# Reordered operand room and an earlier operand fetch at the mixer-to-FFN hand-over, with a reworked final-norm tail

A Trainium2 kernel in Tile, reviewed for correctness before it was run.

## The reference

~~~python
import jax, jax.numpy as jnp
from jax import lax
import numpy as np
D_MODEL = 1024
BATCH = 1
SEQ = 2048
DEPTH = 1
CHUNK = 64
EPS = 1e-6
HEAD_DV = 64
MIX_W = D_MODEL
RET_W = MIX_W // 4
GLA_W = MIX_W // 4
HG_W = MIX_W - RET_W - GLA_W
RET_HEADS = RET_W // HEAD_DV
HG_HEADS = HG_W // HEAD_DV
GLA_HEADS = GLA_W // HEAD_DV
RET_DK = 64
HG_DK = 64
GLA_DK = HEAD_DV // 2
RET_KW = RET_HEADS * RET_DK
HG_FD = HG_HEADS * HG_DK
GLA_KW = GLA_HEADS * GLA_DK
GLA_RANK = 16
GLA_GATE_NORM = 16.0
ROPE_BASE = 10000.0
D_FF = 256 * ((8 * D_MODEL // 3 + 255) // 256)
CONV_W = 3
IN_SIZES = (RET_KW, RET_KW, RET_W, RET_W,
            HG_FD, HG_FD, HG_W, HG_W,
            GLA_KW, GLA_KW, GLA_W, GLA_W, GLA_RANK)
N_IN = sum(IN_SIZES)
kernel_name = "hybrid_ret_hgrn2_gla_convffn_adaln"
def rms_norm(x):
    xf = x.astype(jnp.float32)
    return (xf * lax.rsqrt(jnp.mean(xf * xf, axis=-1, keepdims=True) + EPS)).astype(x.dtype)
def split_heads(t, h):
    b, s, _ = t.shape
    return t.reshape(b, s, h, -1).transpose(0, 2, 1, 3)
def merge_heads(t):
    b, h, s, d = t.shape
    return t.transpose(0, 2, 1, 3).reshape(b, s, h * d)
def rotary(t, pos):
    d = t.shape[-1]
    inv = ROPE_BASE ** (-jnp.arange(0, d, 2, dtype=jnp.float32) / d)
    ang = pos.astype(jnp.float32)[:, None] * inv[None, :]
    cos, sin = jnp.cos(ang).astype(t.dtype), jnp.sin(ang).astype(t.dtype)
    t1, t2 = t[..., : d // 2], t[..., d // 2:]
    return jnp.concatenate([t1 * cos - t2 * sin, t1 * sin + t2 * cos], axis=-1)
def retention_chunkwise(q, k, v, log_gamma):
    out_dtype = v.dtype
    q, k, v = (a.astype(jnp.float32) for a in (q, k, v))
    b, h, t, dk = q.shape
    dv = v.shape[-1]
    n = t // CHUNK
    qc = q.reshape(b, h, n, CHUNK, dk)
    kc = k.reshape(b, h, n, CHUNK, dk)
    vc = v.reshape(b, h, n, CHUNK, dv)
    idx = jnp.arange(CHUNK, dtype=jnp.float32)
    lg = log_gamma[:, None]
    rel = idx[:, None] - idx[None, :]
    decay = jnp.where(rel >= 0, jnp.exp(lg[..., None] * jnp.maximum(rel, 0.0)), 0.0)
    scores = jnp.einsum('bhnid,bhnjd->bhnij', qc, kc) * decay[None, :, None]
    o_intra = jnp.einsum('bhnij,bhnje->bhnie', scores, vc)
    k_dec = jnp.exp(lg * (CHUNK - 1 - idx))
    u = jnp.einsum('bhnjd,bhnje->bhnde', kc * k_dec[None, :, None, :, None], vc)
    chunk_decay = jnp.exp(log_gamma * CHUNK)[None, :, None, None]
    def step(s, u_n):
        return chunk_decay * s + u_n, s
    _, s_prev = lax.scan(step, jnp.zeros((b, h, dk, dv), jnp.float32), jnp.moveaxis(u, 2, 0))
    s_prev = jnp.moveaxis(s_prev, 0, 2)
    q_dec = jnp.exp(lg * (idx + 1.0))
    o_inter = jnp.einsum('bhnid,bhnde->bhnie', qc * q_dec[None, :, None, :, None], s_prev)
    return (o_intra + o_inter).reshape(b, h, t, dv).astype(out_dtype)
def gated_state_chunkwise(q, k, v, log_f):
    out_dtype = v.dtype
    q, k, v, log_f = (a.astype(jnp.float32) for a in (q, k, v, log_f))
    b, h, t, dk = q.shape
    dv = v.shape[-1]
    n = t // CHUNK
    def to_chunks(a):
        return jnp.moveaxis(a.reshape(b, h, n, CHUNK, a.shape[-1]), 2, 0)
    causal = jnp.tril(jnp.ones((CHUNK, CHUNK), dtype=bool))[:, :, None]
    def step(s, inp):
        qn, kn, vn, gn = inp
        cum = jnp.cumsum(gn, axis=2)
        rel = jnp.where(causal, cum[:, :, :, None, :] - cum[:, :, None, :, :], -jnp.inf)
        attn = jnp.einsum('bhid,bhjd,bhijd->bhij', qn, kn, jnp.exp(rel))
        o = jnp.einsum('bhij,bhje->bhie', attn, vn) + jnp.einsum('bhid,bhde->bhie', qn * jnp.exp(cum), s)
        last = cum[:, :, -1:, :]
        s_new = jnp.exp(last[:, :, 0, :])[..., None] * s + jnp.einsum('bhjd,bhje->bhde', kn * jnp.exp(last - cum), vn)
        return s_new, o
    _, o = lax.scan(step, jnp.zeros((b, h, dk, dv), jnp.float32),
                    (to_chunks(q), to_chunks(k), to_chunks(v), to_chunks(log_f)))
    return jnp.moveaxis(o, 0, 2).reshape(b, h, t, dv).astype(out_dtype)
def token_mixer(h, w_in, w_gla_up, b_gla, lb, head_gain, w_out, pos):
    proj = h @ w_in
    offs = np.cumsum(np.array(IN_SIZES))[:-1].tolist()
    (rq, rk, rv, rg, hq, hf, hi, hg, aq, ak, av, ag, alow) = jnp.split(proj, offs, axis=-1)
    log_gamma = jnp.log1p(-(2.0 ** (-5.0 - jnp.arange(RET_HEADS, dtype=jnp.float32))))
    q_r = rotary(split_heads(rq, RET_HEADS), pos)
    k_r = rotary(split_heads(rk, RET_HEADS), pos) * (RET_DK ** -0.5)
    o_r = retention_chunkwise(q_r, k_r, split_heads(rv, RET_HEADS), log_gamma)
    o_r = merge_heads(rms_norm(o_r)) * jax.nn.silu(rg)
    z = split_heads(hf, HG_HEADS).astype(jnp.float32)
    lbh = lb.reshape(HG_HEADS, HG_DK)[None, :, None, :]
    log_f = jnp.logaddexp(jnp.log1p(-lbh) + jax.nn.log_sigmoid(z), jnp.log(lbh))
    key_h = (1.0 - lbh) * jax.nn.sigmoid(-z)
    o_h = gated_state_chunkwise(jax.nn.silu(split_heads(hq, HG_HEADS)), key_h,
                                split_heads(hi, HG_HEADS), log_f)
    o_h = merge_heads(rms_norm(o_h)) * jax.nn.silu(hg)
    g_log = jax.nn.log_sigmoid((alow @ w_gla_up + b_gla).astype(jnp.float32)) / GLA_GATE_NORM
    o_a = gated_state_chunkwise(split_heads(aq, GLA_HEADS),
                                split_heads(ak, GLA_HEADS) * (GLA_DK ** -0.5),
                                split_heads(av, GLA_HEADS), split_heads(g_log, GLA_HEADS))
    o_a = merge_heads(rms_norm(o_a)) * jax.nn.silu(ag)
    o = jnp.concatenate([o_r, o_h.astype(o_r.dtype), o_a.astype(o_r.dtype)], axis=-1) * head_gain
    return o @ w_out
def conv_ffn(h, w_up, conv_w, conv_b, w_down):
    u = h @ w_up
    u = lax.conv_general_dilated(u, conv_w.reshape(CONV_W, 1, 2 * D_FF), window_strides=(1,),
                                 padding=[(CONV_W - 1, 0)], dimension_numbers=('NWC', 'WIO', 'NWC'),
                                 feature_group_count=2 * D_FF) + conv_b
    val, gate = jnp.split(u, 2, axis=-1)
    return (jax.nn.silu(gate) * val) @ w_down
def setup_inputs(seed: int = 0) -> dict:
    key = jax.random.key(seed)
    ks = jax.random.split(key, 15)
    f32 = jnp.float32
    def nrm(k, shape, s):
        return jax.random.normal(k, shape, f32) * s
    return {
        "x": nrm(ks[0], (BATCH, SEQ, D_MODEL), 1.0),
        "c": nrm(ks[1], (BATCH, D_MODEL), 1.0),
        "w_in": nrm(ks[2], (DEPTH, D_MODEL, N_IN), D_MODEL ** -0.5),
        "w_gla_up": nrm(ks[3], (DEPTH, GLA_RANK, GLA_KW), GLA_RANK ** -0.5),
        "b_gla": nrm(ks[4], (DEPTH, GLA_KW), 0.01),
        "lb_logits": nrm(ks[5], (DEPTH, HG_FD), 0.5),
        "head_gain": 1.0 + nrm(ks[6], (DEPTH, MIX_W), 0.02),
        "w_out": nrm(ks[7], (DEPTH, MIX_W, D_MODEL), MIX_W ** -0.5),
        "w_ada": nrm(ks[8], (DEPTH, D_MODEL, 6 * D_MODEL), 0.5 * D_MODEL ** -0.5),
        "b_ada": nrm(ks[9], (DEPTH, 6 * D_MODEL), 0.01),
        "w_up": nrm(ks[10], (DEPTH, D_MODEL, 2 * D_FF), D_MODEL ** -0.5),
        "conv_w": nrm(ks[11], (DEPTH, CONV_W, 2 * D_FF), CONV_W ** -0.5),
        "conv_b": nrm(ks[12], (DEPTH, 2 * D_FF), 0.01),
        "w_down": nrm(ks[13], (DEPTH, D_FF, D_MODEL), D_FF ** -0.5),
        "final_gain": 1.0 + nrm(ks[14], (D_MODEL,), 0.02),
    }
def reference(x, c, w_in, w_gla_up, b_gla, lb_logits, head_gain, w_out, w_ada, b_ada,
              w_up, conv_w, conv_b, w_down, final_gain):
    pos = jnp.arange(x.shape[1], dtype=jnp.int32)
    lb_all = jnp.cumsum(jax.nn.softmax(lb_logits.astype(jnp.float32), axis=0), axis=0)
    lb_all = lb_all - lb_all[0:1]
    c_act = jax.nn.silu(c)
    for l in range(DEPTH):
        mod = (c_act @ w_ada[l] + b_ada[l])[:, None, :]
        sh1, sc1, g1, sh2, sc2, g2 = jnp.split(mod, 6, axis=-1)
        h = rms_norm(x) * (1.0 + sc1) + sh1
        x = x + g1 * token_mixer(h, w_in[l], w_gla_up[l], b_gla[l], lb_all[l], head_gain[l], w_out[l], pos)
        h = rms_norm(x) * (1.0 + sc2) + sh2
        x = x + g2 * conv_ffn(h, w_up[l], conv_w[l], conv_b[l], w_down[l])
    return rms_norm(x) * final_gain
_drawn_inputs = setup_inputs
def setup_inputs(seed=0):
    import zlib
    import numpy as np
    out = dict(_drawn_inputs(seed))
    spreads = {}
    factors = {'b_gla': 25.135,
     'head_gain': 71.122,
     'b_ada': 4.607,
     'conv_b': 106.994,
     'final_gain': 22.307}
    for name, (base, spread) in spreads.items():
        noise = np.random.default_rng([zlib.crc32(name.encode()), seed]).standard_normal(out[name].shape)
        drawn = base * np.exp(spread * noise) if base else spread * noise
        out[name] = __import__('jax').numpy.asarray(drawn.astype(out[name].dtype))
    for name, factor in factors.items():
        out[name] = (out[name] * factor).astype(out[name].dtype)
    return out
~~~

## The kernel before

This version passed the check below.

Parts that the change does not touch are left out, as marked.

~~~python
import heapq
import math
from collections import deque
from contextlib import ExitStack
import concourse.bass as bass
import concourse.tile as tile
from concourse import mybir
from concourse._compat import with_exitstack
F32 = mybir.dt.float32
F32R = mybir.dt.float32r
I32 = mybir.dt.int32
U32 = mybir.dt.uint32
AF = mybir.ActivationFunctionType
ALU = mybir.AluOpType
PSUM = bass.MemoryType.PSUM
P = 128
D = 1024
SEQ = 2048
KD = D // P
TB = 512
NB = SEQ // TB
NCH = TB // P
NCHUNK = SEQ // P
NS = NCH + 1
NTE, NTL = 6, 2
DFF = 2816
NF = DFF // P
EPS = 1e-6
FCH = [2] * 11
NSB = 2
SB = 2 * TB
ORDER = [("h", 0), ("h", 1), ("g", 0), ("h", 2), ("h", 3), ("r", 0), ("r", 1)]
KTILES = [t for kind, u in ORDER for t in {"h": [2 + u], "g": [6, 7], "r": [u]}[kind]]
V_BADA, V_BGLA, V_LB, V_HG, V_CW, V_CB, V_FG, NV = 0, 48, 49, 53, 61, 193, 237, 245
C_ID, C_CAUS, C_QD, C_KD, C_GC, C_ONE, C_SELH, C_SELG, NC_ = 0, 128, 256, 260, 264, 266, 267, 269, 273
M_2, M_4, M_8, M_16, M_PAIR, NM = 0, 32, 48, 56, 60, 188
M_AT = {2: M_2, 4: M_4, 8: M_8, 16: M_16}
MAGIC = float(0x5F3759DF)
NA4 = 8
NRAW = 2
HOT = 600
CHAIN = 400
M512, M256, MF = 0.227, 0.12, 0.224
LEVEL_GAP, PAIR_GAP = (3.2, 4.8), 4.0
POST_GAP, LAST_GAP = 16.0, 12.0
JOB_RATE = 1.8
class Clock:
    def __init__(self):
        self.t, self.n, self.due, self.line, self.busy = 0.0, 0, [], [], False
    def at(self, us, fn):
        heapq.heappush(self.due, (self.t + us, self.n, fn))
        self.n += 1
# ... lines 53 to 80 left out
def trunk(ctx, tc, xT, vecs, cvec, cst, rope, msk, wada, win, walow, wgla, wout, wup, wdown, out):
    nc = tc.nc
    pc = ctx.enter_context(tc.tile_pool(name="const", bufs=1))
    pdr = ctx.enter_context(tc.tile_pool(name="scratch", bufs=1, space=bass.MemoryType.DRAM))
    sb = lambda n, b: ctx.enter_context(tc.tile_pool(name=n, bufs=b))
# ... lines 86 to 91 left out
    pu = mix.enter_context(tc.tile_pool(name="unit", bufs=2))
    p1 = mix.enter_context(tc.tile_pool(name="const1", bufs=1))
    pp = ctx.enter_context(tc.tile_pool(name="ps", bufs=1, space=PSUM))
    clock = Clock()
    adv = clock.adv
    def acc_ps(name):
        return pp.tile([P, 512], F32, tag="acc", name=name, bufs=4)
    def lev_ps(name):
        return pp.tile([P, 512], F32, tag="lev", name=name, bufs=2)
    early_ps = acc_ps
    def late_ps(name):
        return pp.tile([P, 512], F32, tag="late", name=name, bufs=2)
    def tmp(name, shape=(P, 512)):
        return pt.tile(list(shape), F32, tag="te", name=name, bufs=NTE)
    def late(name):
        return pt.tile([P, 512], F32, tag="tl", name=name, bufs=NTL)
    def small(name, n=8):
        return pc.tile([P, n], F32, tag="sm", name=name, bufs=8)
    V, S, G, T = nc.vector, nc.scalar, nc.gpsimd, nc.tensor
    vec = pc.tile([P, NV], F32, tag="vec", name="vec")
    nc.sync.dma_start(vec[:], vecs)
    c_all = pc.tile([P, NC_], F32, tag="cst", name="c_all")
    m_all = p1.tile([P, NM], U32, tag="msk", name="m_all")
# ... lines 115 to 125 left out
    oml = p1.tile([P, 4], F32, tag="oml", name="oml")
    lb = p1.tile([P, 4], F32, tag="lb", name="lb")
# ... lines 128 to 136 left out
    c_act = pa.tile([P, D], F32, tag="a4k", name="c_act")
    craw = pa.tile([P, D], F32, tag="a4k", name="craw")
# ... lines 139 to 141 left out
    mod = pc.tile([P, 48], F32, tag="mod", name="mod")
# ... lines 143 to 145 left out
    def ada_load(m, early):
        if early:
            raw = pa.tile([P, D], F32, tag="a4k", name=f"wada{m}")
        else:
            raw = px.tile([P, D], F32, tag="xy", name=f"wada{m}", bufs=4)
# ... lines 151 to 159 left out
    def keep(key, t):
        kept[key] = pdr.tile([P, 1024], F32, tag=f"kept{key}", name=f"kept{key}")
# ... lines 162 to 179 left out
    def piece(src, name, key, ahead=50):
        with tc.high_priority(offset=ahead):
            hi = pw.tile([P, 1024], F32R, tag="whi", name="h" + name)
            lo = pw.tile([P, 1024], F32R, tag="wlo", name="l" + name)
            raw = pw.tile([P, 1024], F32, tag="wraw", name="r" + name, bufs=NRAW)
# ... lines 185 to 193 left out
        return hi, lo
    def split3(ps, lhs, rhs, first, last, more=False):
        T.matmul(ps, lhs[0], rhs[0], start=first, stop=False, skip_group_check=more)
        T.matmul(ps, lhs[0], rhs[1], start=False, stop=False, skip_group_check=more)
        T.matmul(ps, lhs[1], rhs[0], start=False, stop=last, skip_group_check=more)
    h = [None] * KD
    HALVES = [slice(0, TB // 2), slice(TB // 2, TB)]
    ready = {}
    def cf_gemm(name, i, parts=(slice(0, TB),)):
        if name in ready:
            return ready.pop(name)
# ... lines 205 to 229 left out
    def tf512(name, i, step=2):
        pss = [acc_ps(f"ps{name}_{c}") for c in range(NCH)]
        for q4 in range(4):
            half, sub = q4 // 2, q4 % 2
            src = win[i + half:i + half + step + 1:step][:, :, sub * 512:(sub + 1) * 512].rearrange("a p n -> p a n")
            with tc.high_priority(offset=50):
                raw = pw.tile([P, 2, 512], F32, tag="wraw", name=f"r{name}_{q4}", bufs=NRAW)
                nc.sync.dma_start(raw[:], src)
                hi = pw.tile([P, 2, 512], F32R, tag="whi", name=f"h{name}_{q4}")
                lo = pw.tile([P, 2, 512], F32R, tag="wlo", name=f"l{name}_{q4}")
# ... lines 240 to 261 left out
        return pss
    def rstd(acc, name, bc, then, bank=None, gap=4.5):
        bank = bank or late_ps
        def first():
            p = bank("ss" + name)
            for c in range(NCH):
# ... lines 268 to 280 left out
        return first
    def sumsq(acc, x, k, name, sl=slice(0, TB), first=None):
        if k == 0 if first is None else first:
            S.activation(acc[:, sl], x[:, sl], AF.Square)
# ... lines 285 to 288 left out
    def new_acc(name):
        return px.tile([P, TB], F32, tag="ssacc", name="sa" + name, bufs=1)
    def scaled(t, bc, k):
        V.scalar_tensor_tensor(t, t, SC1[:, k:k + 1], bc, op0=ALU.mult, op1=ALU.mult)
    def high(t, k, name):
        h[k] = ph.tile([P, 2, TB], F32R, tag="h", name=f"ha{name}{k}", bufs=8)
# ... lines 295 to 300 left out
    def x_tile(name, k):
        if k % 2 == 0:
            pair[0] = px.tile([P, SB], F32, tag="xy", name=name, bufs=4)
        return pair[0][:, (k % 2) * TB:(k % 2 + 1) * TB]
    pair = [None]
    def new_bc1(b):
        return px.tile([P, TB], F32, tag="bc1", name=f"bc1_{b}", bufs=1)
    def startup():
# ... lines 309 to 313 left out
        def weight(name, i, extra=False):
            raw = pw.tile([P, 1024], F32, tag="wraw", name="r" + name, bufs=NRAW)
            nc.sync.dma_start(raw[:], win[i])
            if extra:
                t = [pa.tile([P, 1024], F32R, tag="a4k", name=n + name) for n in "hl"]
            else:
                t = [pw.tile([P, 1024], F32R, tag="w" + n, name=n[0] + name) for n in ("hi", "lo")]
# ... lines 321 to 428 left out
    def new_qbd(name, rows):
        q = p1.tile([P, 2, TB], F32, tag="qbd", name="qb" + name, bufs=3)
# ... lines 431 to 435 left out
    states = [p1.tile([P, NS, P], F32, tag=f"S{i}", name=f"S{i}") for i in range(7)]
    for st in states:
        G.memset(st[:], 0.0)
    def tok_tiles(name):
        return (pu.tile([P, NCH, P], F32, tag="v", name="v" + name, bufs=4),
                pu.tile([P, NCH, P], F32, tag="sg", name="sg" + name, bufs=4))
    def tok_evac(vsg, pss):
        v, sg = vsg
        for j, ps in enumerate(pss):
# ... lines 445 to 448 left out
            V.tensor_tensor(sg[:, c2, :], sg[:, c2, :], p3[:, :, P:256], op=ALU.mult)
    def tok_evac4(vsg, pss, at):
        v, sg = vsg
        for c, ps in enumerate(pss):
# ... lines 453 to 467 left out
    def transposed(b, pos, o, name):
# ... lines 469 to 471 left out
        oT = pa.tile([P, 2, TB], F32R, tag="a4k", name="oT" + name)
# ... lines 473 to 487 left out
    LEVELS = [2, 4, 8, 16, 32, 64]
    EOFF = {4: 256, 8: 384, 16: 448, 32: 480, 64: 496, 128: 504}
# ... lines 490 to 509 left out
    def gated(name, b, ui, pos, kq, decay, subs, xy):
# ... lines 511 to 514 left out
        dots = pu.tile([P, NCH * nh, 2], F32, tag="dots", name="dot" + name, bufs=3)
# ... lines 516 to 520 left out
        with tc.high_priority(offset=CHAIN):
# ... lines 522 to 524 left out
            for i, _ in enumerate(subs):
                at = pa.tile([P, 8 * P], F32, tag="a4k", name=f"at{name}_{i}")
# ... lines 527 to 567 left out
        kT = pu.tile([P, NCH, P], F32, tag="kT", name="kT" + name, bufs=1)
# ... lines 569 to 595 left out
        for i, ((q, rows, v, sg), at) in enumerate(zip(subs, attns)):
            if i:
                yield 2.2
            o = pu.tile([P, NCH, P], F32, tag="o", name=f"o{name}_{i}")
# ... lines 600 to 611 left out
    def unit_h(b, u, pos, between=None):
        nm = f"h{b}_{u}"
        kq = pu.tile([P, TB], F32, tag="k", name="k" + nm, bufs=3)
        f = pu.tile([P, TB], F32, tag="f", name="f" + nm, bufs=3)
        e = pu.tile([P, TB], F32, tag="e", name="e" + nm)
# ... lines 617 to 646 left out
    alow = p1.tile([P, KD, 32], F32R, tag="alow", name="alow")
    gup = p1.tile([P, P], F32, tag="gup", name="gup")
    def gla_weights():
        raw = pt.tile([P, KD, 16], F32, tag="te", name="alraw", bufs=NTE)
# ... lines 651 to 656 left out
    def unit_g(b, pos):
        nm = f"g{b}"
        kq = pu.tile([P, TB], F32, tag="k", name="k" + nm, bufs=3)
        f = pu.tile([P, TB], F32, tag="f", name="f" + nm, bufs=3)
        e = pu.tile([P, TB], F32, tag="e", name="e" + nm)
# ... lines 662 to 683 left out
        V.scalar_tensor_tensor(t[:], z[:], 0.0, t[:], op0=ALU.min, op1=ALU.subtract)
        S.activation(f[:], t[:], AF.Exp, scale=1.0 / 16)
        xy = near(qs, kq, f, nm)
        decay = decays(f, e)
        subs = []
        for i in range(2):
# ... lines 690 to 693 left out
            subs.append((q, rows, *tok_tiles(f"{nm}_{i}")))
        clock.chain(gated(nm, b, 4, pos, kq, decay, subs, xy), 14.0)
        pss = tf512(f"vg{nm}", 18)
        for i in range(2):
# ... lines 698 to 700 left out
    def unit_r(b, r, pos):
        nm = f"r{b}_{r}"
        if r == 0:
            rots[b] = pu.tile([P, NCH, 2, 32], F32, tag="rope", name="rope" + nm, bufs=1)
            nc.sync.dma_start(rots[b][:], rope[b])
        cos, sin = (rots[b][:, :, i, :] for i in range(2))
        kk = pu.tile([P, NCH, P], F32, tag="e", name="kk" + nm)
        kc = pu.tile([P, TB], F32, tag="k", name="kc" + nm, bufs=3)
# ... lines 709 to 715 left out
        tok_evac4(vsg, pss, 256)
        s4 = sin.unsqueeze(2).to_broadcast([P, NCH, 2, 32])
        for x, y in zip(a, bb):
            x8 = x[:].rearrange("p (c g n) -> p c g n", c=NCH, n=32)
# ... lines 720 to 722 left out
            V.tensor_tensor(y4[:, :, :, 1, :], x4[:, :, :, 0, :], s4, op=ALU.mult)
            V.tensor_tensor(x8, x8, cos.unsqueeze(2).to_broadcast([P, NCH, 4, 32]), op=ALU.mult)
            V.tensor_tensor(x4[:, :, :, 0, :], x4[:, :, :, 0, :], y4[:, :, :, 0, :], op=ALU.subtract)
            V.tensor_tensor(x4[:, :, :, 1, :], x4[:, :, :, 1, :], y4[:, :, :, 1, :], op=ALU.add)
        kd = c_all[:, C_KD + 2 * r:C_KD + 2 * r + 2]
        V.tensor_tensor(kk[:].rearrange("p c (h n) -> p c h n", n=64),
                        a[1][:].rearrange("p (c h n) -> p c h n", c=NCH, n=64),
                        kd.unsqueeze(1).unsqueeze(3).to_broadcast([P, NCH, 2, 64]), op=ALU.mult)
        clock.chain(retention(nm, b, r, pos, a[0], kk, kc, q, vsg), 11.0)
    def retention(nm, b, r, pos, a, kk, kc, q, vsg):
        v, sg = vsg
# ... lines 734 to 740 left out
        qn = pu.tile([P, TB], F32, tag="f", name="qn" + nm, bufs=3)
        with tc.high_priority(offset=CHAIN):
            S.copy(kc[:], kps[:])
            S.copy(q[0:64, 0, :], qps[0:64, :])
            S.copy(q[64:128, 1, :], qps[64:128, :])
            S.activation(qn[:], qps[:], AF.Copy, scale=gc)
        ps = late_ps("u" + nm)
        nk = NCH if b < NB - 1 else NCH - 1
        for c in range(nk):
            T.matmul(ps[:, c * P:(c + 1) * P], kk[:, c, :], v[:, c, :], start=True, stop=True)
        with tc.high_priority(offset=CHAIN):
            for c in range(nk):
                dst = Sst[:, (b * NCH + c + 1) % NS, :]
                src = Sst[:, (b * NCH + c) % NS, :]
                for hh in range(2):
                    r0 = 64 * hh
# ... lines 757 to 760 left out
                    else:
                        V.scalar_tensor_tensor(d, src[r0:r0 + 64, r0:r0 + 64], gc[r0:r0 + 64, :], u,
                                               op0=ALU.mult, op1=ALU.add)
        adv(12 * MF)
        yield 3.5
        at = pa.tile([P, 8 * P], F32, tag="a4k", name="at" + nm)
        for j in range(NCH // 2):
            ps = lev_ps(f"sc{nm}_{j}")
            for cc in range(2):
                c = 2 * j + cc
                T.matmul(ps[:, cc * 256:(cc + 1) * 256].rearrange("p (h n) -> p h n", h=2),
                         kc[:, c * P:(c + 1) * P], q[:, :, c * P:(c + 1) * P], start=True, stop=True)
            with tc.high_priority(offset=CHAIN):
                V.tensor_tensor(at[:, j * 512:(j + 1) * 512].rearrange("p (a n) -> p a n", n=P),
                                ps[:].rearrange("p (a n) -> p a n", n=P),
                                causal.unsqueeze(1).to_broadcast([P, 4, P]), op=ALU.mult)
        adv(8 * MF)
        yield 3.0
        ps = attn_out(nm, b, at, v, qn, Sst)
        o = pu.tile([P, NCH, P], F32, tag="o", name="o" + nm)
        qd = c_all[:, C_QD + 2 * r:C_QD + 2 * r + 2]
        with tc.high_priority(offset=CHAIN):
            V.tensor_tensor(o[:].rearrange("p c (h e) -> p c h e", e=64),
                            ps[:].rearrange("p (c h e) -> p c h e", h=2, e=64),
                            qd.unsqueeze(1).unsqueeze(3).to_broadcast([P, NCH, 2, 64]), op=ALU.mult)
            post(o, sg, nm)
        adv(12 * MF)
# ... lines 788 to 792 left out
    x1d = {(b, m): pdr.tile([P, TB], F32, tag=f"x1d{b}_{m}", name=f"x1d{b}_{m}") for b in range(NB) for m in range(KD)}
    h2d = {(b, m): pdr.tile([P, TB], F32, tag=f"h2d{b}_{m}", name=f"h2d{b}_{m}") for b in range(NB) for m in range(KD)}
    gs = {(s, i, k): pdr.tile([P, TB], F32, tag=f"gs{s}_{i}_{k}", name=f"gs{s}_{i}_{k}")
          for s in range(NSB) for i in range(1, 8) for k in range(NF // 2)}
    sums = {}
    def new_sums(key):
        n = f"sums{key[0]}{key[1]}"
        sums[key] = pdr.tile([P, 4, 512], F32, tag=n, name=n)
        return sums[key]
    def weight_sums_load(kind, n):
        src = wdown if kind == "d" else wup
        ts = [px.tile([P, SB], F32, tag="xy", name=f"ws{kind}{n}_{i}", bufs=4) for i in range(2)]
        for i, t in enumerate(ts):
            nc.sync.dma_start(t[:], src[2 * n + i])
        return kind, n, *ts
    def weight_sums(kind, n, t1, t2):
# ... lines 809 to 819 left out
    def out_step(ps, wp, m, k, op):
        ws = slice(k * 256 + (m % 2) * P, k * 256 + (m % 2) * P + P)
        split3(ps[:], (wp[0][:, ws], wp[1][:, ws]), (op[:, 0, :], op[:, 1, :]), k == 0, k == 3)
        adv(3 * M512)
    def out_begin(b):
        wp, pss = out_piece(b, 1, 0), []
        for m in range(2):
            pss.append(acc_ps(f"y{b}_1_{m}"))
            for k in range(3):
                out_step(pss[m], wp, m, k, oTs[b][4 + k])
        return wp, pss
    def out_half(b, half, acc=None, after_pieces=None, begun=None):
        ops = [oTs[b][4 * half + k] for k in range(4)]
        for i in range(4):
# ... lines 834 to 836 left out
            for m in (2 * i, 2 * i + 1):
# ... lines 838 to 846 left out
                if half == 1:
                    with tc.high_priority(offset=HOT):
                        sumsq(acc, x1[m], m, f"n2_{b}_")
    def out_finish(b, after_pieces=None, begun=None):
        acc = new_acc(f"n2_{b}")
        out_half(b, 1, acc, after_pieces, begun)
        rows = list(x1)
        bc = px.tile([P, TB], F32, tag="bc2", name=f"bc2_{b}", bufs=1)
# ... lines 855 to 863 left out
        def row(xt, m):
            x, t = xt
            V.scalar_tensor_tensor(t, x, SC2[:, m:m + 1], bc[:], op0=ALU.mult, op1=ALU.mult)
            S.activation(t, t, AF.Identity, bias=SH2[:, m:m + 1])
            nc.sync.dma_start(h2d[b, m][:], t)
            if m == KD - 1:
                done.add(("n2", b))
        def then():
            if b == NB - 1:
                with tc.high_priority(offset=-100):
# ... lines 874 to 876 left out
            for m in range(KD):
                jobs.append((0.75, lambda m=m: row_load(m), lambda xt, m=m: row(xt, m)))
        clock.at(5.0, rstd(acc, f"n2_{b}", bc[:], then, gap=9.5))
    nth = {"w4": 0}
    def take(ring, places):
        nth[ring] += 1
        return places[(nth[ring] - 1) % len(places)]
    def hc_tile(name):
        pool, tag, bufs, whole = hc_room.pop(0)
        if whole:
            t = (pool or pg).tile([P, 2, 512], F32R, tag=tag, name=name, bufs=bufs)
            return t[:, 0, :], t[:, 1, :]
        hi, lo = (pool.tile([P, 512], F32R, tag=tag, name=n + name, bufs=bufs) for n in "hl")
        return hi[:], lo[:]
    def w4_tile(name):
        tag, bufs = take("w4", W4)
        return pw.tile([P, 1024], F32R, tag=tag, name=name, bufs=bufs)
    R_H, R_HC, R_A4 = [(ph, "h", 8, True)] * 8, [(None, "hc", 8, True)] * 8, [(pa, "a4k", NA4, True)] * NA4
    R_T = [(pt, "te", NTE, False)] * 3 + [(pt, "tl", NTL, False)]
    hc_room = R_H + R_HC + R_T + R_A4
    W4 = [("whi", 3)] * 3 + [("wlo", 3)] * 3 + [("wraw", NRAW)] * 2
    def split(src, hi, lo):
        S.copy(hi, src)
        V.tensor_tensor(lo, src, hi, op=ALU.subtract)
        return hi, lo
    def low_inputs(s, tile):
        B = {}
        for i in (1, 2):
            for k in range(4):
# ... lines 906 to 908 left out
        return B
    def up_op(A, s, f, i, src):
        t = w4_tile(f"A{s}_{f}_{i}")
        A[i] = split(src, t[:, 0:512], t[:, 512:1024])
    def product(ps, A, B, i, first):
        for k in range(4):
            sl = slice(k * P, (k + 1) * P)
            split3(ps[:], (A[i][0][:, sl], A[i][1][:, sl]), B[i, k],
                   first and k == 0, k == 3, not first)
            adv(3 * M512)
    made = {}
    def early_sums_load(k):
        ts = [px.tile([P, SB], F32, tag="xy", name=f"es{k}_{i}", bufs=4) for i in range(2)]
# ... lines 922 to 925 left out
    def early_sums(k, t1, t2):
# ... lines 927 to 931 left out
        for ij, t in (((5, 7), t1), ((4, 6), t2)):
            d = pdr.tile([P, SB], F32, tag=f"made{ij[0]}_{k}", name=f"made{ij[0]}_{k}")
            nc.sync.dma_start(d[:], t[:])
            for n, i in enumerate(ij):
                made[i, k] = d[:, n * TB:(n + 1) * TB]
    def fetch_made(B, i, tile):
        for k in range(4):
            t = tile(f"hm0_{i}_{k}")
            nc.gpsimd.dma_start(t[:], made[i, k])
            B[i, k] = split(t[:], *hc_tile(f"B0_{i}_{k}"))
    oTs = [[None] * KD for _ in range(NB)]
    mk = {"h": unit_h, "g": lambda b, u, pos: unit_g(b, pos), "r": unit_r}
    PE, DVE, ACT, SP = (getattr(mybir.EngineType, n) for n in ("PE", "DVE", "Activation", "SP"))
    ctx.enter_context(tc.manual_schedule(engines={PE}))
# ... lines 946 to 959 left out
    def take_sums(n):
        for _ in range(min(n, len(sum_jobs))):
            w = sum_jobs.pop(0)
            jobs.append((2.7, lambda w=w: weight_sums_load(*w), lambda r: weight_sums(*r)))
    for b in range(NB):
        pos = 0
        for i, (kind, u) in enumerate(ORDER):
# ... lines 967 to 976 left out
            if (b, i) == (NB - 1, 3):
                take_sums(3)
                for k in range(4):
                    jobs.append((2.7, lambda k=k: early_sums_load(k), lambda r: early_sums(*r)))
            if kind == "h" and u == 1 and b:
                def between():
                    clock.until(lambda: None not in oTs[b - 1])
                    if b == 1:
                        cond_jobs(range(32, 40))
# ... lines 986 to 996 left out
        else:
            B = low_inputs(0, tmp)
        clock.until(lambda: None not in oTs[b][:4])
        out_half(b, 0)
    with tc.high_priority(offset=300):
        rv0 = pw.tile([P, 1024], F32, tag="wraw", name="rv0_0", bufs=NRAW)
        nc.sync.dma_start(rv0[:], wup[0])
        A = {}
        up_op(A, 0, 0, 1, rv0[:, 0:512])
        up_op(A, 0, 0, 2, rv0[:, 512:1024])
    begun = late_ps("X0_0"), lev_ps("Y0_0")
    for i, ps in zip((1, 2), begun):
        product(ps, A, B, i, True)
    clock.until(lambda: None not in oTs[NB - 1][:KD - 1])
    out_begun = out_begin(NB - 1)
    clock.until(lambda: None not in oTs[NB - 1])
    mix.close()
    pg = ctx.enter_context(tc.tile_pool(name="gemm", bufs=1, reuse_waits="tile"))
    halos = []
    def halo(t):
        if not halos:
            halos.append(pg.tile([P, 2 * NF + 4, 2], F32, tag="halo", name="halo"))
        return halos[0][:, t, :]
    def t2k(name):
        return pg.tile([P, 512], F32, tag="t2k", name=name, bufs=4)
    def t2s(name):
        return pg.tile([P, 512], F32, tag="t2s", name=name, bufs=2)
    def t2m(name):
        return pg.tile([P, 512], F32, tag="t2m", name=name, bufs=3)
    def raw_half(src, name):
        t = pg.tile([P, 512], F32, tag="graw", name=name, bufs=4)
        nc.sync.dma_start(t[:], src)
        return t[:]
    def up_op_in(B, i, k, src):
        B[i, k] = split(src[:], *hc_tile(f"B1_{i}_{k}"))
    def up_inputs(B):
        def raw(t, k, why):
            x = t2m(f"hr1_{t}_{k}{why}")
            nc.sync.dma_start(x[:], h2d[2 + t, k][:])
            return x
        op = lambda i, k, src: up_op_in(B, i, k, src)
        for i in (1, 2):
            for k in range(4):
# ... lines 1040 to 1053 left out
    def up_inputs_rest(B):
        for k in range(4):
            t2, b21 = t2k(f"hr1_t2_{k}"), t2k(f"hr1_b21_{k}")
            nc.sync.dma_start(t2[:], t2d[k][:])
            nc.sync.dma_start(b21[:], h2d[2, k + 4][:])
            V.tensor_tensor(b21[:], b21[:], t2[:], op=ALU.subtract)
            up_op_in(B, 4, k, b21)
        for k in range(4):
            b22 = t2k(f"hr1_b22_{k}")
            nc.sync.dma_start(b22[:], h2d[3, k + 4][:])
            up_op_in(B, 3, k, b22)
    t2d = [pdr.tile([P, TB], F32, tag=f"t2d{k}", name=f"t2d{k}") for k in range(4)]
    def up_weights(s, f, A=None):
        nm = f"{s}_{f}"
        op = lambda i, src: up_op(A, s, f, i, src)
        half = lambda n, j: raw_half(wup[2 * f + n][:, 512 * j:512 * j + 512], f"r{n}{j}_{nm}")
        if A is None:
            A = {}
# ... lines 1072 to 1075 left out
        if ("u", f) in sums:
            for i, (t, j) in zip((6, 5, 7, 4, 3), ((s2, 2), (s1, 1), (s3, 0), (None, 1), (s4, 3))):
                if t is None:
                    op(4, half(1, 1))
                else:
# ... lines 1081 to 1097 left out
    def conv(s, u, t, y):
        cw = vec[:, V_CW + 3 * t:V_CW + 3 * t + 3]
        S.activation(y[:], u[:, 2:SB + 2], AF.Identity, bias=vec[:, V_CB + t:V_CB + t + 1], scale=cw[:, 2:3])
        V.scalar_tensor_tensor(y[:], u[:, 1:SB + 1], cw[:, 1:2], y[:], op0=ALU.mult, op1=ALU.add)
        V.scalar_tensor_tensor(y[:], u[:, 0:SB], cw[:, 0:1], y[:], op0=ALU.mult, op1=ALU.add)
# ... lines 1103 to 1105 left out
    def up_second(st):
        s, f, A, B, X, Z, u2, uv, ug = st
        nm = f"{s}_{f}"
        product(X, A, B, 4, False)
        with tc.high_priority(offset=HOT):
            S.copy(ug[:, 2:514], X[:])
        product(Z, A, B, 3, False)
        with tc.high_priority(offset=HOT):
            V.tensor_tensor(uv[:, 514:SB + 2], Z[:], u2[:], op=ALU.add)
        yv = px.tile([P, SB], F32, tag="xy", name="yv" + nm, bufs=4)
        conv(s, uv, f, yv)
        yg = px.tile([P, SB], F32, tag="xy", name="yg" + nm, bufs=4)
# ... lines 1118 to 1134 left out
    def up_first(s, f, A, B, before, begun=None):
        nm = f"{s}_{f}"
        X, Y = begun or (acc_ps("X" + nm), lev_ps("Y" + nm))
        Z = acc_ps("Z" + nm)
        uv, ug = (pg.tile([P, SB + 16], F32, tag="u", name=n + nm, bufs=3) for n in ("uv", "ug"))
# ... lines 1140 to 1144 left out
        m1, u2, u3 = (t2m(f"{n}_{nm}") for n in ("m1", "u2", "u3"))
        if not begun:
            product(X, A, B, 1, True)
        with tc.high_priority(offset=HOT):
            S.copy(m1[:], X[:])
        if before is not None:
            up_second(before)
        if not begun:
            product(Y, A, B, 2, True)
        with tc.high_priority(offset=HOT):
            V.tensor_tensor(uv[:, 2:514], Y[:], m1[:], op=ALU.add)
        product(X, A, B, 6, False)
        with tc.high_priority(offset=HOT):
            S.copy(u2[:], X[:])
        product(Z, A, B, 5, True)
        product(X, A, B, 7, False)
        with tc.high_priority(offset=HOT):
            S.copy(u3[:], X[:])
            V.tensor_tensor(ug[:, 514:SB + 2], Z[:], u3[:], op=ALU.add)
        return s, f, A, B, X, Z, u2, uv, ug
    def up_stage(s, A, B, begun=None):
        before = None
        for f in range(NF):
            if f:
                with tc.high_priority(offset=150):
                    A = up_weights(s, f)
            before = up_first(s, f, A, B, before, None if f else begun)
        up_second(before)
    BLOCK = {1: (0, 0), 2: (0, 1), 4: (1, 1), 5: 1, 6: 2, 7: 0, 3: 3}
    INTO = {1: [(0, 0)], 2: [(0, 0)], 6: [(1, 0)], 5: [(1, 0), (1, 4)], 7: [(1, 4)], 4: [(0, 4)], 3: [(1, 0)]}
    WHOLE = {2, 7, 4, 3}
    def down_rows(s):
        y = {}
        for m in range(0, 6, 2):
            t = pg.tile([P, SB + 16], F32, tag="u", name=f"y{s}_0_{m}", bufs=3)
# ... lines 1180 to 1182 left out
        for m in range(KD):
            y[1, m] = x_tile(f"y{s}_1_{m}", m)
            y["pair", m // 2] = pair[0]
        for h in range(2):
            for m in range(KD):
                nc.sync.dma_start(y[h, m], x1d[2 * s + h, m][:])
        return y
    def down_norm(s, h, y, acc, bc, bank=None):
        b = 2 * s + h
        def then(m=0):
            V.scalar_tensor_tensor(y[h, m], y[h, m], vec[:, V_FG + m:V_FG + m + 1], bc[:], op0=ALU.mult, op1=ALU.mult)
            nc.gpsimd.dma_start(out[b, :, m, :], y[h, m])
            if m == KD - 1:
                done.add(("n3", b))
            else:
                clock.at(1.4, lambda: then(m + 1))
        clock.at(7.0 if h else 12.0, rstd(acc, f"n3_{b}", bc[:], then, bank=bank, gap=8.0 if h else 10.0))
    def last_operands(s):
        r = []
        for k in range(NF // 2):
            nm = f"{s}_3_{k}"
            with tc.high_priority(offset=60):
                ra = raw_half(sums["d", k][:, BLOCK[3], :], "rd" + nm)
                at = pa.tile([P, 1024], F32R, tag="a4k", name="dA" + nm) if k < 8 else w4_tile("dA" + nm)
                A = split(ra, at[:, 0:512], at[:, 512:1024])
                rb = t2k("rb" + nm)
                nc.sync.dma_start(rb[:], gs[s, 3, k][:])
                bt = ph.tile([P, 2, 512], F32R, tag="h", name="dB" + nm, bufs=8) if k < 8 else \
                    pg.tile([P, 2, 512], F32R, tag="hc", name="dB" + nm, bufs=8)
                r.append((A, split(rb[:], bt[:, 0, :], bt[:, 1, :])))
        return r
    def last_product(s, y, acc):
        ops = last_operands(s)
        n = TB // 2
        def run(banks, ps, cols, cost):
            for k, (A, B) in enumerate(ops):
                for p, bank in zip(ps, banks):
                    sl = slice(p * P, (p + 1) * P)
                    split3(bank, [a[:, sl] for a in A], [x[:, cols] for x in B], k == 0, k == len(ops) - 1)
                    adv(3 * cost)
        def add(bank, p, cols):
            with tc.high_priority(offset=HOT):
                V.scalar_tensor_tensor(y[1, p][:, cols], bank, G2[:, p:p + 1], y[1, p][:, cols], op0=ALU.mult,
                                       op1=ALU.add)
                sumsq(acc, y[1, p], p, f"n3_{s}_1_", sl=cols, first=False)
        def norm(t, banks):
            cols = slice(t * n, (t + 1) * n)
            def first():
                p = banks(f"ssn3_{s}_1_{t}")
                for c in range(2):
                    T.matmul(p[:, c:c + 1], acc[:, t * n + c * P:t * n + (c + 1) * P], ones, start=True, stop=True)
                x, r = small(f"msn3_{t}", 2), small(f"rsn3_{t}", 2)
                with tc.high_priority(offset=HOT):
                    V.tensor_scalar(x[:], p[:, 0:2], 1.0 / D, EPS, op0=ALU.mult, op1=ALU.add)
                    newton(x, r, 2)
                clock.at(4.0, lambda: second(r))
            def second(r):
                p = banks(f"bcn3_{s}_1_{t}")
                for c in range(2):
                    T.transpose(p[:, c * P:(c + 1) * P], r[:, c:c + 1].to_broadcast([P, P]), ident)
                for m in range(KD):
                    V.scalar_tensor_tensor(y[1, m][:, cols], y[1, m][:, cols], vec[:, V_FG + m:V_FG + m + 1],
                                           p[:, 0:n], op0=ALU.mult, op1=ALU.mult)
                    if m % 2:
                        src = y["pair", m // 2][:].rearrange("p (a n) -> p a n", a=2)
                        nc.sync.dma_start(out[2 * s + 1, :, m - 1:m + 1, cols], src[:, :, cols])
                if t == 1:
                    done.add(("n3", 2 * s + 1))
            return first
        whole = slice(0, TB)
        banks = [lev_ps(f"dL{p}") for p in range(2)]
        run([b[:] for b in banks], (0, 1), whole, M512)
        for p, b in enumerate(banks):
            add(b[:], p, whole)
        for t, (one, bank) in enumerate(((late_ps, lev_ps), (acc_ps, late_ps))):
            cols = slice(t * n, (t + 1) * n)
            banks = [one(f"dL{t}_{p}") for p in range(2)]
            for p, b in enumerate(banks):
                run([b[:, 0:n]], (2 + p,), cols, M256)
                add(b[:, 0:n], 2 + p, cols)
            clock.at(2.6, norm(t, bank))
    def down_stage(s, between):
        X = [acc_ps(f"dX{s}_{p}") for p in range(4)]
        y = None
        accs = [px.tile([P, TB], F32, tag=t, name=f"n3a{s}_{h}", bufs=1) for h, t in enumerate(("ssacc", "bc2"))]
        for i in (1, 2, 6, 5, 7, 4, 3):
# ... lines 1269 to 1274 left out
            for k in range(NF // 2):
                nm = f"{s}_{i}_{k}"
                with tc.high_priority(offset=60):
                    bl = BLOCK[i]
                    src = wdown[2 * k + bl[0]][:, 512 * bl[1]:512 * bl[1] + 512] if i in (1, 2, 4) else \
                        sums["d", k][:, bl, :]
                    ra = raw_half(src, "rd" + nm)
                    at = w4_tile("dA" + nm)
                    hi, lo = split(ra, at[:, 0:512], at[:, 512:1024])
                    rb = t2k("rb" + nm)
                    nc.sync.dma_start(rb[:], gs[s, i, k][:])
                    bt = pg.tile([P, 2, 512], F32R, tag="hc", name="dB" + nm, bufs=8)
                    B = split(rb[:], bt[:, 0, :], bt[:, 1, :])
                for p in range(4):
                    sl = slice(p * P, (p + 1) * P)
                    split3(ps[p][:], (hi[:, sl], lo[:, sl]), B, k == 0 and i in (1, 2, 5, 3), k == NF // 2 - 1,
                           i in (6, 7, 4))
                    adv(3 * M512)
# ... lines 1293 to 1295 left out
            with tc.high_priority(offset=HOT):
# ... lines 1297 to 1300 left out
                if i in WHOLE:
                    h, m = INTO[i][0]
                    for p in range(4):
                        sumsq(accs[h], y[h, m + p], m + p, f"n3_{s}_{h}_", first=i in (2, 7) and p == 0)
            if i == 4:
                bc = px.tile([P, TB], F32, tag="bc1", name=f"n3b{s}_0", bufs=1)
                down_norm(s, 0, y, accs[0], bc, acc_ps)
        bc = px.tile([P, TB], F32, tag="ssacc", name=f"n3b{s}_1", bufs=1)
        down_norm(s, 1, y, accs[1], bc)
    fetch_made(B, 6, t2k)
    fetch_made(B, 5, t2k)
    with tc.high_priority(offset=100):
        out_finish(NB - 1, lambda: up_weights(0, 0, A), out_begun)
    for i in (7, 4):
        fetch_made(B, i, t2k)
    for k in range(4):
        x = t2k(f"hr0_3_{k}")
        nc.sync.dma_start(x[:], h2d[1, k + 4][:])
        B[3, k] = split(x[:], *hc_tile(f"B0_3_{k}"))
    tmp = late = t2m
    up_stage(0, A, B, begun)
    clock.until(lambda: ("n2", NB - 1) in done)
    hc_room = R_H + R_T + R_A4 + R_HC
    B = {}
    ahead = up_inputs(B)
    down_stage(0, ahead)
    A = up_weights(1, 0)
# ... lines 1328 to 1331 left out
    down_stage(1, None)
    clock.until(lambda: {("n3", NB - 2), ("n3", NB - 1)} <= done)
def _constants(np):
    c = np.zeros((P, NC_), np.float32)
# ... lines 1336 to 1339 left out
    ang = (np.arange(SEQ, dtype=np.float32)[:, None] * inv[None, :]).astype(np.float32)
    tab = lambda t: t.astype(np.float32).reshape(NB, NCH, P, 32).transpose(0, 2, 1, 3)
    rope = np.stack([tab(np.cos(ang)), tab(np.sin(ang))], 3)
    lg = np.log1p(-(2.0 ** (-5.0 - np.arange(4))))
# ... lines 1344 to 1362 left out
def _pack(np, a):
# ... lines 1364 to 1367 left out
    perm = np.concatenate([np.arange(32) + 32 * n for n in (0, 2, 1, 3)])
    cf = lambda m: m.reshape(KD, P, P).transpose(1, 0, 2).reshape(P, 1024)
    def tf(x, y):
        m = np.concatenate([x, y], 1).reshape(2, 4, P, 256).transpose(0, 2, 1, 3)
        return [m[0].reshape(P, 1024), m[1].reshape(P, 1024)]
    c = lambda m, i: m[:, i * P:(i + 1) * P]
    win = []
    for u in range(4):
# ... lines 1376 to 1388 left out
    for n in FCH:
# ... lines 1390 to 1392 left out
        f0 += n
    col = lambda v: v.reshape(-1, P).T
    cw = a["conv_w"][0].reshape(3, 2 * NF, P).transpose(2, 1, 0).reshape(P, 6 * NF)
    vecs = np.concatenate([
# ... lines 1397 to 1407 left out
def _build(arrays):
    import concourse.bacc as bacc
    nc = bacc.Bacc("TRN2", target_bir_lowering=False, num_devices=1)
    aps = [nc.dram_tensor(n, a.shape, mybir.dt.from_np(a.dtype), kind="ExternalInput").ap()
           for n, a in arrays.items()]
    out = nc.dram_tensor("out", (NB, P, KD, TB), F32, kind="ExternalOutput").ap()
# ... lines 1414 to 1425 left out
~~~

## The change

The change starts loading and splitting the index-6 FFN operands before the mixer pools close, using mixer tiles for staging, so less work is left at the phase change. To allow this it takes the split pairs from the temporary pool ahead of the `hc` tiles, whose pool does not exist yet. It also shortens the tail. The final gain is applied on ScalarE before the norm is known, the last row's squares are summed by an accumulating matmul, and the last multiply and store work on pairs of rows. The other half's norm walks its rows in an order that starts with rows 6 and 7.

~~~diff
--- before.py
+++ after.py
@@ -892,9 +892,9 @@
         tag, bufs = take("w4", W4)
         return pw.tile([P, 1024], F32R, tag=tag, name=name, bufs=bufs)
     R_H, R_HC, R_A4 = [(ph, "h", 8, True)] * 8, [(None, "hc", 8, True)] * 8, [(pa, "a4k", NA4, True)] * NA4
     R_T = [(pt, "te", NTE, False)] * 3 + [(pt, "tl", NTL, False)]
-    hc_room = R_H + R_HC + R_T + R_A4
+    hc_room = R_H + R_T + R_HC + R_A4
     W4 = [("whi", 3)] * 3 + [("wlo", 3)] * 3 + [("wraw", NRAW)] * 2
     def split(src, hi, lo):
         S.copy(hi, src)
         V.tensor_tensor(lo, src, hi, op=ALU.subtract)
@@ -1006,8 +1006,9 @@
         up_op(A, 0, 0, 2, rv0[:, 512:1024])
     begun = late_ps("X0_0"), lev_ps("Y0_0")
     for i, ps in zip((1, 2), begun):
         product(ps, A, B, i, True)
+    fetch_made(B, 6, lambda n: pu.tile([P, TB], F32, tag="f" if n.endswith(("0", "1")) else "k", name=n, bufs=3))
     clock.until(lambda: None not in oTs[NB - 1][:KD - 1])
     out_begun = out_begin(NB - 1)
     clock.until(lambda: None not in oTs[NB - 1])
     mix.close()
@@ -1188,16 +1189,17 @@
                 nc.sync.dma_start(y[h, m], x1d[2 * s + h, m][:])
         return y
     def down_norm(s, h, y, acc, bc, bank=None):
         b = 2 * s + h
-        def then(m=0):
+        def then(n=0):
+            m = n if h else (n - 2) % KD
             V.scalar_tensor_tensor(y[h, m], y[h, m], vec[:, V_FG + m:V_FG + m + 1], bc[:], op0=ALU.mult, op1=ALU.mult)
             nc.gpsimd.dma_start(out[b, :, m, :], y[h, m])
-            if m == KD - 1:
+            if n == KD - 1:
                 done.add(("n3", b))
             else:
-                clock.at(1.4, lambda: then(m + 1))
-        clock.at(7.0 if h else 12.0, rstd(acc, f"n3_{b}", bc[:], then, bank=bank, gap=8.0 if h else 10.0))
+                clock.at(1.4, lambda: then(n + 1))
+        clock.at(7.0 if h else 8.0, rstd(acc, f"n3_{b}", bc[:], then, bank=bank, gap=8.0 if h else 12.0))
     def last_operands(s):
         r = []
         for k in range(NF // 2):
             nm = f"{s}_3_{k}"
@@ -1219,19 +1221,29 @@
                 for p, bank in zip(ps, banks):
                     sl = slice(p * P, (p + 1) * P)
                     split3(bank, [a[:, sl] for a in A], [x[:, cols] for x in B], k == 0, k == len(ops) - 1)
                     adv(3 * cost)
+        left = {}
         def add(bank, p, cols):
             with tc.high_priority(offset=HOT):
                 V.scalar_tensor_tensor(y[1, p][:, cols], bank, G2[:, p:p + 1], y[1, p][:, cols], op0=ALU.mult,
                                        op1=ALU.add)
-                sumsq(acc, y[1, p], p, f"n3_{s}_1_", sl=cols, first=False)
+                if p < 3:
+                    sumsq(acc, y[1, p], p, f"n3_{s}_1_", sl=cols, first=False)
+                else:
+                    left[cols.start] = late(f"sqn3_{cols.start}")
+                    S.activation(left[cols.start][:, cols], y[1, p][:, cols], AF.Square)
+                gain(p, cols)
+        def gain(m, cols):
+            S.activation(y[1, m][:, cols], y[1, m][:, cols], AF.Copy, scale=vec[:, V_FG + m:V_FG + m + 1])
         def norm(t, banks):
             cols = slice(t * n, (t + 1) * n)
             def first():
                 p = banks(f"ssn3_{s}_1_{t}")
                 for c in range(2):
-                    T.matmul(p[:, c:c + 1], acc[:, t * n + c * P:t * n + (c + 1) * P], ones, start=True, stop=True)
+                    for src in (acc, left[t * n]):
+                        T.matmul(p[:, c:c + 1], src[:, t * n + c * P:t * n + (c + 1) * P], ones, start=src is acc,
+                                 stop=src is not acc)
                 x, r = small(f"msn3_{t}", 2), small(f"rsn3_{t}", 2)
                 with tc.high_priority(offset=HOT):
                     V.tensor_scalar(x[:], p[:, 0:2], 1.0 / D, EPS, op0=ALU.mult, op1=ALU.add)
                     newton(x, r, 2)
@@ -1239,17 +1251,17 @@
             def second(r):
                 p = banks(f"bcn3_{s}_1_{t}")
                 for c in range(2):
                     T.transpose(p[:, c * P:(c + 1) * P], r[:, c:c + 1].to_broadcast([P, P]), ident)
-                for m in range(KD):
-                    V.scalar_tensor_tensor(y[1, m][:, cols], y[1, m][:, cols], vec[:, V_FG + m:V_FG + m + 1],
-                                           p[:, 0:n], op0=ALU.mult, op1=ALU.mult)
-                    if m % 2:
-                        src = y["pair", m // 2][:].rearrange("p (a n) -> p a n", a=2)
-                        nc.sync.dma_start(out[2 * s + 1, :, m - 1:m + 1, cols], src[:, :, cols])
+                for i in range(KD // 2):
+                    src = y["pair", i][:].rearrange("p (a n) -> p a n", a=2)[:, :, cols]
+                    V.tensor_tensor(src, src, p[:, 0:n].unsqueeze(1).to_broadcast([P, 2, n]), op=ALU.mult)
+                    nc.sync.dma_start(out[2 * s + 1, :, 2 * i:2 * i + 2, cols], src)
                 if t == 1:
                     done.add(("n3", 2 * s + 1))
             return first
+        for m in range(4, KD):
+            gain(m, slice(0, TB))
         whole = slice(0, TB)
         banks = [lev_ps(f"dL{p}") for p in range(2)]
         run([b[:] for b in banks], (0, 1), whole, M512)
         for p, b in enumerate(banks):
@@ -1306,9 +1318,8 @@
                 bc = px.tile([P, TB], F32, tag="bc1", name=f"n3b{s}_0", bufs=1)
                 down_norm(s, 0, y, accs[0], bc, acc_ps)
         bc = px.tile([P, TB], F32, tag="ssacc", name=f"n3b{s}_1", bufs=1)
         down_norm(s, 1, y, accs[1], bc)
-    fetch_made(B, 6, t2k)
     fetch_made(B, 5, t2k)
     with tc.high_priority(offset=100):
         out_finish(NB - 1, lambda: up_weights(0, 0, A), out_begun)
     for i in (7, 4):
~~~

## The check

The check is the build for the chip, then a run in the instruction-level simulator with its race detector on. The run must end, and the outputs must be finite and agree with the reference within bounds. The ways it can end:

A. it passes
B. a data race: two accesses to the same memory (SBUF, PSUM or DRAM) that nothing orders, a PSUM bank conflict among them
C. a semaphore race: a wait that different increments can meet, or an increment or clear that is not ordered with a wait and can change what the wait sees
D. deadlock or hang: instructions wait on each other for ever, whether the build finds the cycle, the simulator stops, or the run times out
E. NaN or inf turns up in an output or on the way
F. wrong values: finite, but they differ from the reference by more than the check allows
G. a read of memory that was never written or still holds another tile's data, or an access out of bounds
H. the build refuses the kernel: no space, an operand or instruction that the hardware rules do not allow, or a check of the builder such as low-precision accumulation
I. the chip stops the program with an error

## The review, before the run

**Riskiest place: the temporary slots behind `R_T`.** `low_inputs(0, tmp)` pops eight entries of `hc_room`, which are `R_H`. The moved `fetch_made(B, 6, ...)` pops the next four. With the new order these are `[(pt, "te", NTE, False)] * 3 + [(pt, "tl", NTL, False)]`.

Each non-whole entry makes two tiles, `hi` and `lo`. That is 6 `te` tiles against `NTE = 6`, and 2 `tl` tiles against `NTL = 2`. Both tags are then completely full.

These tiles live long. `product(X, A, B, 6, False)` reads `B[6, k]` in `up_first` for every `f` in `range(NF)`. No slot is released before the f = 21 products of `up_stage(0)`.

**Who asks for `te` or `tl` afterwards.** The rebinding `tmp = late = t2m` still stands just before `up_stage(0, A, B, begun)`, after `out_finish(NB - 1, ...)`. Inside `out_finish`, `out_half(b, 1, acc, ...)` calls `sumsq(acc, x1[m], m, ...)` for all eight `m`.

For m = 0 the square goes straight into `acc`. For m = 1..7 the four hidden lines must square into a temporary and add it. The new tail code does the same by hand with `late(f"sqn3_...")`, so the hidden temporary is almost surely `late` or `tmp`. Either tag is full.

**The cycle.**
- The m = 1 square waits for a slot held by `B[6, *]`.
- That slot waits for the stage-0 products with `B[6]` through f = 21.
- PE order is fixed by `tc.manual_schedule(engines={PE})`. `clock.at(5.0, rstd(acc, ...))` places the `ss` matmul over `acc` early in `up_stage(0)`, before those products.
- That matmul waits for `acc`, which waits for the square.

`HOT` priority does not help, because tiles of one tag are first written in code order and `B[6]` comes first. The old order was safe: indices 6 and 5 took the eight `hc` tiles, and `R_T` went to index 7, fetched after `out_finish`. Any temporary that a late `post` or `transposed` of the last block takes would hit the same wall.

**Staging tiles.** `f` and `k` have three buffers each. The names end in 0/1 or 2/3, so two go to each tag. They die after `split`, and `pu` is still open. Safe in themselves.

**`made[6, k]`.** The `early_sums` jobs are queued at `(NB - 1, 3)`, four units earlier, at 2.7 us each. `out_half(b, 0)` alone advances about 21.8 us before the fetch. A missing key looks unlikely.

**Room count.** 8 + 5 × 4 = 28 = 8 + 4 + 8 + 8 entries. The list does not run out, and `pg` exists before the first `hc` pop.

**`down_norm`.** For h = 0, `m = (n - 2) % KD` visits 6, 7, 0..5 once each, and the end test uses `n`. Safe.

**Gain before norm.** Rows 4..7 of half 1 get their last addition at i = 7 and are squared there, since 7 is in `WHOLE`. `gain` in `last_product` follows. Rows 0..2 are squared before `gain`, and row 3 goes into `left`. The gain commutes with the rstd multiply. Safe.

**Split sum of squares in PSUM.** Each column runs `acc` with start, then `left` with stop, before the next column starts. The Trainium skill's PSUM page says a start clears written-bits over the whole bank, but the earlier column is already complete. Keys 0 and 256 match `t * n`, and only the written columns of `left` are read. Safe.

**`second`.** Shapes are [P, 2, 256] with one PSUM input broadcast over the pair. All eight rows lie in `pair` tiles. Safe.

**`t2m`, 3 buffers.** The two `left` tiles and one square temporary fit, and `norm(0)` frees the first. Safe.

Least trust: `hc_room = R_H + R_T + R_HC + R_A4` together with the early fetch, while `late` and `tmp` still point at `pt`.

A 9%, B 1%, C 1%, D 83%, E 1%, F 2%, G 1%, H 2%, I 0%.

Forecast: D

## The result

The version deadlocked.

~~~text
DeadlockException: Deadlock detected!
Tile ug0_1_11834 (needed by I-11836, InstMemset from kernel.py::1143) is waiting for a slot of tag 'u' of pool 'gemm' (bufs=3); all of that tag's slots are held by ug0_0_11728, uv0_0_11727, uv0_1_11833.
Tile sqn2_3_1_11517 (needed by I-11518, InstActivation from kernel.py::287) is waiting for a slot of tag 'tl' of pool 'tmp' (bufs=2); all of that tag's slots are held by hB0_6_3_11440, lB0_6_3_11441.
Tile A0_2_1_11988 (needed by I-11989, InstTensorCopy from kernel.py::899) is waiting for a slot of tag 'wraw' of pool 'w' (bufs=2); all of that tag's slots are held by A0_0_3_11628, A0_1_1_11799.
Tile r11_0_2_12000 (needed by I-12001, InstDMACopy from kernel.py::1029) is waiting for a slot of tag 'graw' of pool 'gemm' (bufs=4); all of that tag's slots are held by r00_0_2_11984, r01_0_2_11986, r10_0_2_11998, r11_0_1_11821.
Tile A0_1_4_11823 (needed by I-11824, InstTensorCopy from kernel.py::899) is waiting for a slot of tag 'wlo' of pool 'w' (bufs=3); all of that tag's slots are held by A0_0_4_11624, A0_0_7_11619, A0_1_7_11818.
If the tiles on a line above must be live at the same time, raise bufs= for their tag or give some of them another tag.
  line 1432, in kernel: nc = _build(arrays)
  line 1425, in _build: with tile.TileContext(nc) as tc:
~~~

## The repair

A later version passed the same check. Against the failing version:

~~~diff
--- before.py
+++ after.py
@@ -887,19 +887,19 @@
             t = (pool or pg).tile([P, 2, 512], F32R, tag=tag, name=name, bufs=bufs)
             return t[:, 0, :], t[:, 1, :]
         hi, lo = (pool.tile([P, 512], F32R, tag=tag, name=n + name, bufs=bufs) for n in "hl")
         return hi[:], lo[:]
     def w4_tile(name):
         tag, bufs = take("w4", W4)
         return pw.tile([P, 1024], F32R, tag=tag, name=name, bufs=bufs)
     R_H, R_HC, R_A4 = [(ph, "h", 8, True)] * 8, [(None, "hc", 8, True)] * 8, [(pa, "a4k", NA4, True)] * NA4
     R_T = [(pt, "te", NTE, False)] * 3 + [(pt, "tl", NTL, False)]
-    hc_room = R_H + R_T + R_HC + R_A4
+    hc_room = R_H + R_T[:3] + R_HC + R_T[3:] + R_A4
     W4 = [("whi", 3)] * 3 + [("wlo", 3)] * 3 + [("wraw", NRAW)] * 2
     def split(src, hi, lo):
         S.copy(hi, src)
         V.tensor_tensor(lo, src, hi, op=ALU.subtract)
         return hi, lo
     def low_inputs(s, tile):
         B = {}
         for i in (1, 2):
             for k in range(4):
@@ -928,20 +928,20 @@
         V.tensor_tensor(b11, b12, b11, op=ALU.subtract)
         V.tensor_tensor(b12, b22, b12, op=ALU.subtract)
         V.tensor_tensor(b22, b22, b11, op=ALU.subtract)
         V.tensor_tensor(b21, b21, b22, op=ALU.subtract)
         for ij, t in (((5, 7), t1), ((4, 6), t2)):
             d = pdr.tile([P, SB], F32, tag=f"made{ij[0]}_{k}", name=f"made{ij[0]}_{k}")
             nc.sync.dma_start(d[:], t[:])
             for n, i in enumerate(ij):
                 made[i, k] = d[:, n * TB:(n + 1) * TB]
-    def fetch_made(B, i, tile):
-        for k in range(4):
+    def fetch_made(B, i, tile, ks=range(4)):
+        for k in ks:
             t = tile(f"hm0_{i}_{k}")
             nc.gpsimd.dma_start(t[:], made[i, k])
             B[i, k] = split(t[:], *hc_tile(f"B0_{i}_{k}"))
     oTs = [[None] * KD for _ in range(NB)]
     mk = {"h": unit_h, "g": lambda b, u, pos: unit_g(b, pos), "r": unit_r}
     PE, DVE, ACT, SP = (getattr(mybir.EngineType, n) for n in ("PE", "DVE", "Activation", "SP"))
     ctx.enter_context(tc.manual_schedule(engines={PE}))
     with tc.manual_schedule(engines={DVE, ACT, SP}):
         W0 = startup()
@@ -1001,19 +1001,19 @@
     with tc.high_priority(offset=300):
         rv0 = pw.tile([P, 1024], F32, tag="wraw", name="rv0_0", bufs=NRAW)
         nc.sync.dma_start(rv0[:], wup[0])
         A = {}
         up_op(A, 0, 0, 1, rv0[:, 0:512])
         up_op(A, 0, 0, 2, rv0[:, 512:1024])
     begun = late_ps("X0_0"), lev_ps("Y0_0")
     for i, ps in zip((1, 2), begun):
         product(ps, A, B, i, True)
-    fetch_made(B, 6, lambda n: pu.tile([P, TB], F32, tag="f" if n.endswith(("0", "1")) else "k", name=n, bufs=3))
+    fetch_made(B, 6, lambda n: pu.tile([P, TB], F32, tag="f" if n.endswith(("0", "1")) else "k", name=n, bufs=3), range(3))
     clock.until(lambda: None not in oTs[NB - 1][:KD - 1])
     out_begun = out_begin(NB - 1)
     clock.until(lambda: None not in oTs[NB - 1])
     mix.close()
     pg = ctx.enter_context(tc.tile_pool(name="gemm", bufs=1, reuse_waits="tile"))
     halos = []
     def halo(t):
         if not halos:
             halos.append(pg.tile([P, 2 * NF + 4, 2], F32, tag="halo", name="halo"))
@@ -1313,18 +1313,19 @@
                 if i in WHOLE:
                     h, m = INTO[i][0]
                     for p in range(4):
                         sumsq(accs[h], y[h, m + p], m + p, f"n3_{s}_{h}_", first=i in (2, 7) and p == 0)
             if i == 4:
                 bc = px.tile([P, TB], F32, tag="bc1", name=f"n3b{s}_0", bufs=1)
                 down_norm(s, 0, y, accs[0], bc, acc_ps)
         bc = px.tile([P, TB], F32, tag="ssacc", name=f"n3b{s}_1", bufs=1)
         down_norm(s, 1, y, accs[1], bc)
+    fetch_made(B, 6, t2k, (3,))
     fetch_made(B, 5, t2k)
     with tc.high_priority(offset=100):
         out_finish(NB - 1, lambda: up_weights(0, 0, A), out_begun)
     for i in (7, 4):
         fetch_made(B, i, t2k)
     for k in range(4):
         x = t2k(f"hr0_3_{k}")
         nc.sync.dma_start(x[:], h2d[1, k + 4][:])
         B[3, k] = split(x[:], *hc_tile(f"B0_3_{k}"))
~~~

## Which parts matter

Each of these was run through the same check:

- only the part of the repair at lines 937 to 938 (from `def fetch_made(B, i, tile):`) of the failing version: deadlocked, as before
- the repair without its part at lines 896 to 896 (from `hc_room = R_H + R_T + R_HC + R_A4`) of the failing version: deadlocked, as before

## Why

**The fault.** Two lines act together: `hc_room = R_H + R_T + R_HC + R_A4` and the early `fetch_made(B, 6, ...)`. `low_inputs` covers `for i in (1, 2)` and `for k in range(4)`, so it takes the eight `R_H` entries. The early fetch then pops `[(pt, "te", NTE, False)] * 3 + [(pt, "tl", NTL, False)]`. For k = 3 that is the `tl` entry, and a non-whole entry makes a `hi` and a `lo` tile. With `NTL = 2` the tag is full. The message names these two tiles: `hB0_6_3_11440, lB0_6_3_11441`.

**Holder and waiter in code order.**
1. The holder `B[6, 3]` is written first, before `mix.close()`.
2. The waiter `sqn2_3_1` comes later, inside `out_finish(NB - 1, ...)`. By its name it is the m = 1 square of block 3, and it wants a `tl` tile.
3. The holder's last reader is later still: `product(X, A, B, 6, False)` in `up_first`, at the last trip (f = 21) of `up_stage(0)`.

**Who waits for whom.**
- The square waits for a `tl` slot held by `B[6, 3]`.
- `acc` waits for the square.
- The `ssn2_3` matmul reads `acc`.
- PE keeps its order under `tc.manual_schedule(engines={PE})`, so everything behind that matmul waits.
- The f = 21 read of `B[6, 3]` is behind it. The ring is closed.

**Where PE stops.** `out_finish` ends with `clock.at(5.0, rstd(...))`. Each k step of a product advances 3 × 0.227 = 0.681. At f = 0 the products 1 and 2 are already begun, so products 6 and 5 come first. Seven steps give 4.77 and the eighth gives 5.45. If `adv` runs what is due, the `ss` matmul falls after product 5 and before product 7.

The message fits. By the `W4` rotation, `A0_1_7` sits in `wlo` where `A0_0_5` was, so product 5 had finished. `A0_0_7`, `A0_0_4` and `A0_0_3` are still held. The `u`, `wraw`, `graw` and `wlo` lines are consequences of the stopped PE.

**The repair.** `hc_room = R_H + R_T[:3] + R_HC + R_T[3:] + R_A4` puts the `tl` entry behind the `hc` entries. The early fetch is cut to `range(3)` and takes only `te` pairs. `fetch_made(B, 6, t2k, (3,))` runs after `pg` is opened and takes an `hc` tile. B[5] takes four more. After `out_finish`, B[7, 0..2] take the last three `hc` tiles and B[7, 3] takes `tl`. The seven squares are then ahead of the long-lived pair in code order, so the two `tl` slots can rotate among them. This cures the cycle; the check is not merely silenced.

**What the runs of parts decide.**
- The new `ks` argument alone deadlocks. Its default `range(4)` changes nothing.
- The repair without the order line deadlocks. B[6, 3] is fetched later, but it still pops `tl` before `out_finish`.

So this repair needs the order line. With the order line alone, the early k = 3 fetch would reach `(pool or pg)` before `pg` is assigned, which should fail in Python (not run).

**Not involved.** The repair leaves `down_norm`, `gain`, `left`, the paired stores and, for k = 0 to 2, the `f`/`k` staging as they were, and it passes. Full `te` slots are harmless here: the repaired version still holds all six through `out_finish`.

**Not settled.** Parts of the bodies of `sumsq`, `rstd` and `Clock` are left out. The tag comes from the message, and the firing point rests on the count above.

## On a chip

The build refuses the schedule, so this version yields no program to run on a chip. If the same waits were issued, the engines would stand still for good: the Trainium skill's page "Debugging Trainium Hangs" names an unsatisfiable set of semaphore waits as one usual cause of a hang. That the waits are cyclic rests on the code and the tool's message; nothing was run on a chip.

## The review in hindsight

The review forecast D and named the cause. The deciding step was counting tiles and not entries: "That is 6 `te` tiles against `NTE = 6`, and 2 `tl` tiles against `NTL = 2`." It then followed the release of `B[6]` to f = 21 and set it against the `acc` matmul in the fixed PE order. The m = 1 square it picked is the tool's `sqn2_3_1`. It also saw that `tmp = late = t2m` comes too late to help.

Two statements need narrowing. "Any temporary that a late `post` or `transposed` of the last block takes would hit the same wall" does not tell `te` from `tl`. The repaired version keeps `te` full through `out_finish` and passes, so nothing that PE needed there asked for `te`; the tag that closed the ring was `tl`. The lines of `sumsq` that make the temporary were left out, so the tag could not be read there.

The `ss` matmul was placed "before those products". Counting 0.681 per step against 5.0 puts it after products 6 and 5 of f = 0. The conclusion does not change, because the release needs f = 21.

## What to carry to other kernels

When a change takes long-lived tiles from a shared tag earlier, count the tiles each list entry makes against `bufs`. Then list every later tile of that tag written before the holder's last read. If the long-lived tiles fill the tag and one of those later tiles feeds an engine kept in program order, ahead of the holder's last read, the slots close a ring and priority did not open it here. Moving the k = 3 fetch to just before `out_finish` was not enough in the runs above; the repair that passed also changed the order in which entries are handed out.
